# A change to a kernel

A Trainium2 kernel in raw Bass. Each change is traced through the code before it is run; then its result is given, and at the end why.

## The inputs

From the reference program:

~~~python
D_MODEL = 1024
BATCH = 1
SEQ = 512
DEPTH = 1
DEC_BATCH = 1
DEC_SEQ = 64
PAST_LEN = 512
CHUNK = 64
Q_BLOCK = 128
EPS = 1e-6
SSM_HEADS = 16
SSM_HEAD_DIM = 64
SSM_INNER = SSM_HEADS * SSM_HEAD_DIM
SSM_GROUPS = 2
SSM_STATE = 128
CONV_W = 4
CONV_DIM = SSM_INNER + 2 * SSM_GROUPS * SSM_STATE
SB_HEADS = 8
SB_HEAD_DIM = 64
SB_INNER = SB_HEADS * SB_HEAD_DIM
MEM_LEN = 256
MEM_HEADS = 4
MEM_HEAD_DIM = D_MODEL // MEM_HEADS
MOE_GROUPS = 4
EXPERTS_PER_GROUP = 4
N_EXPERTS = MOE_GROUPS * EXPERTS_PER_GROUP
TOP_K_INNER = 2
D_FF_EXPERT = 512
IN_SIZES = (SSM_INNER, CONV_DIM, SSM_HEADS, SB_INNER, SB_INNER, SB_INNER, D_MODEL, D_MODEL)
IN_COLS = sum(IN_SIZES)
kernel_name = "hybrid_ssd_stickbreak_hmoe_stream_step"
~~~

The reference program's inputs, by name, type and shape:

~~~text
x_prompt: float32 [1, 512, 1024]
x_sample: float32 [1, 64, 1024]
cache_sb_k: float32 [1, 1, 512, 8, 64]
cache_sb_v: float32 [1, 1, 512, 8, 64]
state_ssm: float32 [1, 1, 16, 64, 128]
state_conv: float32 [1, 1, 3, 1536]
cache_mem_k: float32 [1, 1, 256, 4, 256]
cache_mem_v: float32 [1, 1, 256, 4, 256]
mem_prompt: float32 [1, 256, 1024]
norm_mix: float32 [1, 1024]
w_in: float32 [1, 1024, 6160]
conv_w: float32 [1, 4, 1536]
conv_b: float32 [1, 1536]
dt_bias: float32 [1, 16]
a_log: float32 [1, 16]
d_skip: float32 [1, 16]
ssm_norm: float32 [1, 1024]
w_ssm_br: float32 [1, 1024, 1024]
w_sb_br: float32 [1, 512, 1024]
w_out: float32 [1, 1024, 1024]
norm_mem_q: float32 [1, 1024]
norm_mem_kv: float32 [1, 1024]
w_mem_q: float32 [1, 1024, 1024]
w_mem_kv: float32 [1, 1024, 2048]
w_mem_o: float32 [1, 1024, 1024]
norm_ffn: float32 [1, 1024]
w_group_router: float32 [1, 1024, 4]
w_expert_router: float32 [1, 1024, 16]
w_gate_e: float32 [1, 16, 1024, 512]
w_up_e: float32 [1, 16, 1024, 512]
w_down_e: float32 [1, 16, 512, 1024]
norm_final: float32 [1024]
~~~

## The kernel

This version passes the check below. Parts that the changes do not touch are left out, as marked.

~~~python
from contextlib import ExitStack
import numpy as np
import concourse.bass as bass
from concourse import mybir
F32 = mybir.dt.float32
F32R = mybir.dt.float32r
U32 = mybir.dt.uint32
BF16 = mybir.dt.bfloat16
ACT = mybir.ActivationFunctionType
ALU = mybir.AluOpType
AX = mybir.AxisListType
P = 128
D = 1024
KD = D // P
LP, LS = 512, 64
T = LP + LS
CH = [(0, 128), (128, 128), (256, 128), (384, 128), (512, 64)]
NC_ = len(CH)
# ... lines 19 to 22 left out
NE, FF, TOPG, EPG = 16, 512, 4, 4
CONV_C = 12
EPS = 1e-6
TS = NC_ * P
CAP = NC_ * P
BIG = 1.0e30
# ... lines 29 to 35 stand in the diff
        self.nc, self.words, self.at, self.count = nc, words, 0, 0
        self.base = -(-nc.sbuf_base // 32) * 32
        self.offset, self.twin = {}, {}
    def mark(self):
        return self.at
    def back(self, at):
        self.at = at
    def flat(self, n, dtype=F32):
        n += -n % 8
        self.count += 1
        t = self.nc.alloc_sbuf_tensor_at(f"buf{self.count}", [P, n * (1 if dtype is F32 else 2)], dtype,
                                         offset=self.base + 4 * self.at)
        self.offset[t.name] = (self.base + 4 * self.at, n)
        self.at += n
        assert self.at <= self.words, (self.at, self.words)
        return t
    def view(self, *shape):
        return shaped(self.flat(int(np.prod(shape))), shape)
    def half(self, *shape):
        return shaped(self.flat((int(np.prod(shape)) + 1) // 2, BF16), shape)
# ... lines 56 to 64 left out
        return bass.AP(tensor=self.twin[name], offset=ap.offset, ap=ap.ap)
# ... lines 66 to 72 left out
def bc(ap, shape):
    return ap.to_broadcast(list(shape))
def encoder_step(nc, I, O):
    ctx = ExitStack()
    with ctx:
        sem_names = []
        def sem(name):
            assert name not in sem_names
            sem_names.append(name)
            return ctx.enter_context(nc.semaphore(name))
        WORDS = 53200
        A = Arena(nc, WORDS)
        r32 = A.rounded
        ps = ctx.enter_context(nc.psum_tensor("ps", [P, 8 * 512], F32))
        bank = lambda b, n=1: ps[:, b * 512:(b + n) * 512]
# ... lines 88 to 93 left out
        X = A.view(NC_, D)
# ... lines 95 to 97 left out
        HT, HT_F, HT_END = A.guarded(KD, T)
        IDENT = A.view(P)
# ... lines 100 to 103 left out
        VT = A.view(100)
# ... lines 105 to 107 left out
        RI = A.view(24)
# ... lines 109 to 111 left out
        G_MIX, G_MKV, G_SSM, G_MQ, G_FFN = (VT[:, 8 * i:8 * i + 8] for i in range(5))
# ... lines 113 to 115 left out
        ring = A.mark()
        RAW = [A.view(WT) for _ in range(NRAW)]
        HI = [A.view(WT) for _ in range(NHI)]
        A.back(ring)
        MSLOT = [A.view(WT) for _ in range(6)]
# ... lines 121 to 130 stand in the diff
        spot = A.mark()
        A.back(base)
        HI_MO = [A.view(WT)]
        A.back(spot - KD * ML)
        HI_MO.append(A.view(WT))
        YSBT = A.view(4, T)
        mix = A.mark()
        VEC = A.view(P)
        CTXR = A.view(P)
        KR = A.view(NC_, 512)
# ... lines 141 to 148 left out
        PKR = A.view(4, 512)
# ... lines 150 to 204 left out
        MKV = A.view(2, 2 * D)
        MC = A.view(2, 2, D)
        late = A.mark()
        KM = A.view(2, KD, ML)
        MTH = A.view(KD, ML)
        A.back(late + 2 * KD * ML)
        PX = [A.view(ML) for _ in range(2)]
        PT = [A.view(2, T) for _ in range(2)]
        NM = A.view(20)
        RS = A.view(20)
        RR = A.view(20)
# ... lines 216 to 224 stand in the diff
        ECAP = A.view(NE)
        W4 = A.view(4)
        TW = A.half(NC_, NE, 5)
        LG = A.view(NC_, 20)
        MX, SM, PSEL, MA, MB, EX, DEN, GA, GB_, RF = (A.view(NC_) for _ in range(10))
        E4, EQ, OHG, LSEL, OH1, L2, OH2 = (A.view(NC_, 4) for _ in range(7))
        TSTR_B, ONES_B = A.half(P), A.half(P)
        MK = A.half(NC_, NE)
        assert A.at <= late
        A.back(late)
        A.view(NC_, D)
        YO = [A.view(D) for _ in range(2)]
# ... lines 237 to 243 stand in the diff
        CNT = A.view(NE)
        TMP, TMP2, DW, POSP, POSM = (A.view(NC_, NE) for _ in range(5))
        R1F, R2F = A.view(NC_), A.view(NC_)
        R12 = A.view(2, NC_)
# ... lines 248 to 252 left out
        TWO = A.half(NC_, 5)
# ... lines 254 to 256 left out
        assert A.at <= late + NC_ * D
# ... lines 258 to 263 left out
        ah_ready, al_ready = sem("ah_ready"), sem("al_ready")
# ... lines 265 to 267 left out
        late_stored = sem("late_stored")
# ... lines 269 to 273 left out
        ss_ready, rl_ready, ri_ready, xn_ready, tp_psum, ht_ready = (
            sem(n) for n in ("ss_ready", "rl_ready", "ri_ready", "xn_ready", "tp_psum", "ht_ready"))
        N_A, N_G, N_I, N_F = 0, 7, 12, 17
# ... lines 277 to 306 left out
        for n, (parts, _) in enumerate(tiles):
# ... lines 308 to 323 left out
        def split_low(dve, n):
            dve.wait_ge(wh_ready, n + 1)
            raw = tile_view(RAW[n % NRAW], n)
            nc.vector.tensor_tensor(r32(raw), raw, w_hi(n), ALU.subtract).then_inc(wl_ready, 1)
        A_HT, A_YSB, A_ZS, A_MG, A_MT, A_HT2, A_OT = 0, 5, 6, 14, 22, 23, 28
        def act_high(hi, src):
            nc.scalar.copy(r32(hi), src).then_inc(ah_ready, 1)
        def act_low(dve, count, src, hi):
            dve.wait_ge(ah_ready, count)
            nc.vector.tensor_tensor(r32(src), src, r32(hi), ALU.subtract).then_inc(al_ready, 1)
# ... lines 334 to 352 left out
        mkv_psum, mkv_rows, km_psum, km_ready = (sem(n) for n in ("mkv_psum", "mkv_rows", "km_psum", "km_ready"))
# ... lines 354 to 357 left out
        mo_psum, x2_ready = sem("mo_psum"), sem("x2_ready")
        retire = {}
        for first, count, psum, groups in ((W_K, 4, kv_psum, NC_), (W_Q, 2, q_psum, 2), (W_X, 6, xb_psum, 2),
                                           (W_Z, 4, zt_psum, 2), (W_DT, 1, dt_psum, 1), (W_O, 4, wo_psum, NC_),
                                           (W_KV, 8, mkv_psum, 2), (W_MQ, 4, q_psum, 2), (W_MO, 4, mo_psum, NC_)):
            for j in range(count):
                retire[first + j] = (psum, groups * (j + 1) + (Q_MEM if first == W_MQ else 0))
        for c in range(KD):
            retire[W_M + 2 * c] = (gb_psum, c + 1)
            retire[W_M + 2 * c + 1] = (sb_psum, c + 1)
        conv_step = sem("conv_step")
# ... lines 369 to 375 stand in the diff
        (gt_psum, gt_ready, ew_used, sg_ready, he_ready, het_psum, het_ready, yo_ready) = (
            sem(n) for n in ("gt_psum", "gt_ready", "ew_used", "sg_ready", "he_ready", "het_psum", "het_ready",
                             "yo_ready"))
        fin_loaded = [sem(f"fin_loaded{i}") for i in range(2)]
# ... lines 380 to 389 left out
        def out_dma(eng, dst, src, done=out_stored):
            eng.dma_start(dst, src).then_inc(done, 16)
            if done is out_stored:
                stored[0] += 1
        def norm_stat(i, src, n, scratch):
            sl = slice(i, i + 1)
            nc.scalar.activation(scratch[:n, :], src, ACT.Square, accum_out=SS[:n, sl]).then_inc(ss_ready, 1)
            nc.scalar.wait_ge(ss_ready, i + 1)
            nc.scalar.activation(RL[:n, sl], SS[:n, sl], ACT.Ln, scale=1.0 / D, bias=CST[:n, 0:1]).then_inc(rl_ready, 1)
            nc.scalar.wait_ge(rl_ready, i + 1)
            nc.scalar.activation(RI[:n, sl], RL[:n, sl], ACT.Exp, scale=-0.5).then_inc(ri_ready, 1)
        def norm_scale(dve, i, src, n, dst, reused):
            dve.wait_ge(ri_ready, i + 1)
            if reused:
                dve.wait_ge(tp_psum, i - 1)
            nc.vector.tensor_scalar(dst, src, RI[:n, i:i + 1], None, ALU.mult).then_inc(xn_ready, 1)
        def norm_banks(i, b0):
            return bank(b0 + 2 * (i % 2), 2).rearrange("p (c n) -> p c n", c=KD)
        def norm_turn(pe, i, src, n, b0):
            pe.wait_ge(xn_ready, i + 1)
            if i >= 2:
                pe.wait_ge(ht_ready, i - 1)
            for c in range(KD):
                last = nc.tensor.transpose(norm_banks(i, b0)[:, c, 0:n], src[:, c * P:(c + 1) * P], IDENT[:n, :n])
            last.then_inc(tp_psum, 1)
        def norm_gain(dve, i, gain, n, b0, dst):
            dve.wait_ge(tp_psum, i + 1)
            nc.vector.tensor_tensor(dst, norm_banks(i, b0)[:, :, 0:n], bc(gain.unsqueeze(2), [P, KD, n]),
                                    ALU.mult).then_inc(ht_ready, 1)
# ... lines 419 to 437 left out
        def one_hot(dve, e, buf):
            nc.vector.tensor_tensor(buf, bc(IOTA.unsqueeze(1), [P, NC_, P]),
                                    bc(POSB[:, :, e:e + 1], [P, NC_, P]), ALU.is_equal).then_inc(g_ready, 1)
        def row_index(dve, e0, e1):
            slots = bank(7)[:, 5 * e0:5 * e1].rearrange("p (e n) -> p e n", n=5)
            go(dve, nc.vector.tensor_copy(TMP2[:, 0, e0:e1], slots[:, :, 0]))
            nc.vector.scalar_tensor_tensor(out=IDX.bitcast(U32)[:, e0:e1], in0=TMP2[:, 0, e0:e1], scalar=float(P),
                                           in1=slots[:, :, 1], op0=ALU.mult, op1=ALU.add).then_inc(idx_ready, 1)
        def route_dve(dve):
# ... lines 447 to 453 left out
            dve.wait_ge(route_const, 4)
# ... lines 455 to 477 left out
            dve.wait_ge(tp_psum, N_I + NC_)
# ... lines 479 to 484 left out
            dve.wait_ge(g_psum, 1)
# ... lines 486 to 488 left out
            dve.wait_ge(g_psum, 2)
            row_index(dve, 1, 3)
        def gate_columns(dve):
# ... lines 492 to 503 left out
            b16 = lambda a: bc(a.unsqueeze(2), [P, NC_, NE])
            go(dve, v.tensor_tensor(DW, S1, b16(GA), ALU.mult))
            go(dve, v.tensor_tensor(TMP, S2, b16(GB_), ALU.mult))
            go(dve, v.tensor_tensor(DW, DW, TMP, ALU.add))
            go(dve, v.tensor_copy(TW[:, :, :, 2], DW))
            go(dve, v.tensor_tensor(DW, DW, TW[:, :, :, 2], ALU.subtract))
            go(dve, v.tensor_copy(TW[:, :, :, 3], DW))
            go(dve, v.tensor_tensor(TW[:, :, :, 4], DW, TW[:, :, :, 3], ALU.subtract))
            route_steps["gates"] = route_count[0]
        def gates_out(dve, e0, e1):
            v = nc.vector
            slots = bank(7)[:, 5 * e0:5 * e1].rearrange("p (e n) -> p e n", n=5)
            go(dve, v.tensor_copy(GATE[:, e0:e1], slots[:, :, 2]))
            go(dve, v.tensor_tensor(GATE2[:, e0:e1], GATE[:, e0:e1], slots[:, :, 3], ALU.add))
# ... lines 518 to 526 stand in the diff
            gates_out(dve, *GROUPS[g])
        def rows_step(dve):
            v = nc.vector
            go(dve, v.tensor_copy(POSP, bank(7)[:, 128:208].rearrange("p (c e) -> p c e", c=NC_)))
# ... lines 531 to 535 left out
            go(dve, v.scalar_tensor_tensor(out=POSP, in0=TMP2, scalar=float((NE - 1) * P), in1=POSP, op0=ALU.mult, op1=ALU.add))
            go(dve, v.tensor_tensor(POSP, POSP, bc(ECAP.unsqueeze(1), [P, NC_, NE]), ALU.add))
            for s_, r, i in ((S1, R1F, 0), (S2, R2F, 1)):
                go(dve, v.tensor_tensor(TMP, POSP, s_, ALU.mult))
                go(dve, v.tensor_reduce(r, TMP, AX.X, ALU.add))
                go(dve, v.tensor_copy(R12[:, i, :].bitcast(U32), r))
            go(dve, v.tensor_reduce(FLAG[:, 0:1], CNT, AX.X, ALU.max))
            v.tensor_copy(FLAG[:, 1:2].bitcast(U32), FLAG[:, 0:1]).then_inc(idx_ready, 1)
        def router_scores(pe, m):
            t0, n = CH[m]
# ... lines 546 to 549 left out
            pe.wait_ge(ht_ready, N_I + m + 1)
# ... lines 551 to 554 left out
        def slot_rows(pe, e, buf, c0, c1):
            for c in range(NC_):
                last = nc.tensor.matmul(bank(7)[:, 5 * e + c0:5 * e + c1], buf[0:CH[c][1], c, :],
                                        TW[0:CH[c][1], c, e, c0:c1], start=(c == 0), stop=(c == NC_ - 1))
            return last
        def route_pe(pe):
# ... lines 561 to 569 left out
            slot_rows(pe, 0, GM[0], 0, 2).then_inc(g_psum, 1)
            pe.wait_ge(g_ready, 3)
            slot_rows(pe, 1, GM[1], 0, 2)
            slot_rows(pe, 2, GM[2], 0, 2).then_inc(g_psum, 1)
            pe.wait_ge(idx_ready, 2)
        def route_gates(pe):
            pe.wait_ge(route, route_steps["gates"])
# ... lines 577 to 592 stand in the diff
                E_TILES.append(w[:, h * nk:(h + 1) * nk, :])
        expert_tiles("w_gate_e", 0)
        for e in range(NE):
            expert_tiles("w_up_e", e)
            if e + 1 < NE:
                expert_tiles("w_gate_e", e + 1)
            expert_tiles("w_down_e", e)
        NT = len(E_TILES)
        def used(name, e):
            return first_half[name, e] + 2
        def e_view(buf, t):
            return buf.rearrange("p (k f) -> p k f", k=E_TILES[t].shape[1])
        def e_raw(t):
            return e_view(MSLOT[t % NMRAW], t)
# ... lines 607 to 610 left out
        def expert_high(act, t):
            if t >= NT:
                return
            if t >= NMHI:
                act.wait_ge(ew_used, t - NMHI + 1)
            act.wait_ge(mring_loaded[t % NMRAW], 16 * (t // NMRAW + 1))
            nc.scalar.copy(e_hi(t), e_raw(t)).then_inc(wh_ready, 1)
        def expert_low(dve, t):
            if t >= NT:
                return
            dve.wait_ge(wh_ready, len(tiles) + t + 1)
            nc.vector.tensor_tensor(e_lo(t), e_raw(t), e_hi(t), ALU.subtract).then_inc(wl_ready, 1)
        A_E = A_OT + KD
        def a_tokens(e):
            return A_E + (1 if e == 0 else 2 * e)
# ... lines 626 to 631 stand in the diff
            sp.wait_ge(mo_psum, 4 * NC_)
# ... lines 633 to 654 stand in the diff
                for c in range(4):
                    last = nc.tensor.matmul(bank(5 + h), het[:, c, :], w[:, c, 512 * h:512 * (h + 1)],
                                            start=(c == 0), stop=(c == 3))
            return last
        def half_rows(pe, t, b, gth, gtl, h):
            pe.wait_ge(wl_ready, len(tiles) + t + 1)
            for i in range(4):
                k = 4 * h + i
                for j, (a, w) in enumerate(((gth, e_hi(t)), (gth, e_lo(t)), (gtl, e_hi(t)))):
                    last = nc.tensor.matmul(bank(b), r32(a[:, k, :]), w[:, i, :], start=(k == 0 and j == 0),
                                            stop=(k == KD - 1 and j == 2))
            last.then_inc(ew_used, 1)
        def half_down(pe, t, heth, hetl, h):
            pe.wait_ge(wl_ready, len(tiles) + t + 1)
            for c in range(2):
                for i in range(2):
                    k = 2 * h + i
                    for j, (a, w) in enumerate(((heth, e_hi(t)), (heth, e_lo(t)), (hetl, e_hi(t)))):
                        last = nc.tensor.matmul(bank(5 + c), r32(a[:, k, :]), w[:, i, 512 * c:512 * (c + 1)],
                                                start=(k == 0 and j == 0), stop=(k == 3 and j == 2))
            last.then_inc(ew_used, 1)
        def experts_pe(pe):
# ... lines 677 to 706 stand in the diff
                for h in range(2):
                    half_down(pe, first_half["w_down_e", e] + h, HETH[e % 2], HET[e % 2], h)
                if e < len(GROUPS):
                    route_group(pe, e)
        def experts_act(act):
            def silu(e):
                act.wait_ge(ew_used, used("w_gate_e", e))
                if e:
# ... lines 715 to 771 stand in the diff
                dve.wait_ge(sg_ready, e + 1)
                dve.wait_ge(ew_used, used("w_up_e", e))
# ... lines 774 to 781 stand in the diff
                if e == 0:
                    dve.wait_ge(g_psum, 3)
# ... lines 784 to 796 stand in the diff
                    pool.wait_ge(idx_ready, e + 1)
                for g, (e0, _) in enumerate(GROUPS):
                    if e == e0:
                        pool.wait_ge(idx_ready, 4 + 2 * g)
                if e >= NXG:
                    pool.wait_ge(gt_psum, e - NXG + 1)
                pool.indirect_dma_start(XG[e % NXG], None, hn_rows,
# ... lines 804 to 810 stand in the diff
                    for j in range(1, NC_):
                        body(e, j)
                        eng.wait_ge(y_stored[0], 16 * (NE // 2) + nth(e, j, 16))
        def nth(e, j, k=1):
            return e * (k * (NC_ - 1)) + k * j
        def oview(i):
            return OSLOT[i].rearrange("p (k f) -> p k f", f=FF if i < 2 else D)
        def ew(e, j, i):
            return NT + nth(e, j, 3) - 2 + i
# ... lines 820 to 829 stand in the diff
            pe = nc.tensor
            pe.wait_ge(g_ready, NE + nth(e, j, 3))
            for c in range(NC_):
                n = CH[c][1]
                last = pe.matmul(bank(7)[:, 0:5], GM[0][0:n, c, :], TWO[0:n, c, :], start=(c == 0), stop=(c == NC_ - 1))
# ... lines 835 to 841 stand in the diff
            pe.wait_ge(he_ready, NE + nth(e, j))
            turn_hidden(HE).then_inc(het_psum, 1)
            pe.wait_ge(het_ready, nth(e, j))
            expert_down(HET[0], oview(2)).then_inc(ew_used, 1)
        def overflow_dve(e, j):
            dve = nc.vector
            dve.tensor_scalar(PC.unsqueeze(2), POSM[:, :, bass.ds(e, 1)], -float(P * j), None, ALU.add).then_inc(g_ready, 1)
            dve.tensor_copy(TWO.unsqueeze(2), TW[:, :, bass.ds(e, 1), :]).then_inc(g_ready, 1)
# ... lines 850 to 865 stand in the diff
            dve.wait_ge(het_psum, NE + nth(e, j))
            dve.tensor_copy(HET[0], bank(4).rearrange("p (c n) -> p c n", c=4)).then_inc(het_ready, 1)
        def overflow_act(e, j):
            act = nc.scalar
# ... lines 870 to 883 stand in the diff
                    overflow_sp(e)
        def moe_pool(pool):
            pool.wait_ge(mo_psum, 1)
            pool.iota(IOTA, [[1, P]], base=0, channel_multiplier=0, allow_small_or_imprecise_dtypes=True).then_inc(route_const, 1)
            pool.iota(ECAP, [[P, NE]], base=0, channel_multiplier=0, allow_small_or_imprecise_dtypes=True).then_inc(route_const, 1)
            for i in range(4):
                last = pool.memset(W4[:, i:i + 1], float(8 >> i))
            last.then_inc(route_const, 1)
            for c in range(NC_):
                pool.memset(TW[:, c, :, 0], float(c))
            pool.iota(TW[:, :, :, 1], [[0, NC_], [0, NE]], base=0, channel_multiplier=1,
# ... lines 895 to 901 stand in the diff
                    for j in range(1, NC_):
                        overflow_pool(e, j)
                        pool.wait_ge(y_stored[0], 16 * (NE // 2) + nth(e, j, 16))
            for i in range(2):
                pool.wait_ge(y_stored[i], 16 * (NE // 2))
# ... lines 907 to 910 left out
            for m, (t0, n) in enumerate(CH):
                pool.wait_ge(fin_ready, m + 1)
                dst = O["y_prompt"][0, t0:t0 + n, :] if m < 4 else O["y_sample"][0]
                out_dma(pool, dst, X[:n, m, :], late_stored)
        def gather_results(pool, rows):
            for m, (t0, n) in enumerate(CH):
                if m >= 2:
                    pool.wait_ge(x3_ready, m - 1)
                for i in range(2):
                    pool.indirect_dma_start(XG[2 * (m % 2) + i][:n, :], None, rows,
                                            bass.IndirectOffsetOnAxis(ap=R12.bitcast(U32)[:n, i, m:m + 1], axis=0)
                                            ).then_inc(fin_loaded[m % 2], 16)
        def moe_act(act):
            for t in range(NMHI):
                expert_high(act, t)
            act.wait_ge(route, route_exps)
            nc.scalar.activation(E4, E4, ACT.Exp).then_inc(route_exp, 1)
            nc.scalar.activation(EX, EX, ACT.Exp).then_inc(route_exp, 1)
            act.wait_ge(idx_ready, 2)
            experts_act(act)
            act.wait_ge(y_stored[0], 16 * (NE // 2))
            overflow(act, overflow_act)
            exp_and_ln()
            for m, (_, n) in enumerate(CH):
                act.wait_ge(x3_ready, m + 1)
                norm_stat(N_F + m, X[:n, m, :], n, SQ2)
        def moe_dve(dve):
# ... lines 938 to 944 stand in the diff
                nc.vector.scalar_tensor_tensor(out=X[:n, m, :], in0=X[:n, m, :], scalar=RI[:n, 17 + m:18 + m], in1=NF[:n, :],
                                               op0=ALU.mult, op1=ALU.mult).then_inc(fin_ready, 1)
            for m, (_, n) in enumerate(CH):
                dve.wait_ge(fin_loaded[m % 2], 32 * (m // 2 + 1))
                nc.vector.tensor_tensor(X[:n, m, :], X[:n, m, :], XG[2 * (m % 2)][:n, :], ALU.add).then_inc(y1_sum, 1)
                dve.wait_ge(y1_sum, m + 1)
                nc.vector.tensor_tensor(X[:n, m, :], X[:n, m, :], XG[2 * (m % 2) + 1][:n, :], ALU.add).then_inc(x3_ready, 1)
# ... lines 952 to 961 left out
        def _(sp):
            xr = I["x_prompt"][0].rearrange("(m p) d -> p m d", p=P)
            def load_rows(dst):
                for m in range(4):
                    sp.dma_start(dst[:, m, :], xr[:, m, :]).then_inc(x_loaded[m], 16)
                sp.dma_start(dst[:LS, 4, :], I["x_sample"][0]).then_inc(x_loaded[4], 16)
            def load(n):
                if n >= NRAW:
                    sp.wait_ge(*retire[n - NRAW])
                for k0, src in tiles[n][0]:
                    sp.dma_start(tile_view(RAW[n % NRAW], n)[:, k0:k0 + src.shape[1], :], src).then_inc(ring_loaded[n % NRAW], 16)
# ... lines 973 to 975 left out
            for m in range(2):
                sp.dma_start(MR[:, m, :], I["mem_prompt"][0, m * P:(m + 1) * P, :]).then_inc(mem_loaded[m], 16)
            load(2)
            load(3)
            sp.dma_start(PVR, I["cache_sb_v"][0, 0].rearrange("(c p) h d -> p c (h d)", p=P)).then_inc(past_loaded, 16)
            sp.wait_ge(xn_ready, 7)
            sp.dma_start(PKR, I["cache_sb_k"][0, 0].rearrange("(c p) h d -> p c (h d)", p=P)).then_inc(past_loaded, 16)
            for n in range(4, W_X + 4):
                load(n)
            sp.wait_ge(ysb_ready, 5)
            sp.wait_ge(out_stored, 16 * KV_STORES)
# ... lines 987 to 990 left out
            sp.wait_ge(gb_psum, KD)
# ... lines 992 to 994 left out
            sp.wait_ge(mg_ready, KD)
            sp.wait_ge(wo_psum, 4 * NC_)
            sp.dma_start(MC[:, 0], I["cache_mem_k"][0, 0].rearrange("(m p) h d -> p m (h d)", p=P)).then_inc(memc_loaded, 16)
            sp.dma_start(MC[:, 1], I["cache_mem_v"][0, 0].rearrange("(m p) h d -> p m (h d)", p=P)).then_inc(memc_loaded, 16)
# ... lines 999 to 1001 left out
            sp.wait_ge(out_stored, 16 * MIX_STORES)
            sp.wait_ge(late_stored, 16 * (4 + NC_))
        @block.gpsimd
        def _(pool):
            rows = [("norm_mix", 0), ("norm_mem_kv", 8), ("ssm_norm", 16), ("norm_mem_q", 24), ("norm_ffn", 32),
# ... lines 1007 to 1010 left out
            pool.dma_start(VEC[52:100, :], I["conv_w"][0].rearrange("j (c p) -> (j c) p", p=P)).then_inc(vec_loaded, 16)
            pool.dma_start(CTXR[0:36, :], I["state_conv"][0, 0].rearrange("j (c p) -> (j c) p", p=P)).then_inc(vec_loaded, 16)
            for i, name in enumerate(("dt_bias", "a_log", "d_skip")):
                pool.dma_start(HCOL[0:NH, i:i + 1], I[name].rearrange("a h -> h a")).then_inc(vec_loaded, 16)
            pool.dma_start(WR[:, :, 0:4], I["w_group_router"][0].rearrange("(k p) n -> p k n", p=P)).then_inc(wr_loaded, 16)
            pool.dma_start(WR[:, :, 4:20], I["w_expert_router"][0].rearrange("(k p) n -> p k n", p=P)).then_inc(wr_loaded, 16)
# ... lines 1017 to 1058 left out
            for v in range(10):
# ... lines 1060 to 1065 left out
                nc.gpsimd.tensor_tensor(DX, XC[:, 4 * g:4 * g + 4, c * P:(c + 1) * P],
                                        bc(DP[:, 4 * g:4 * g + 4].unsqueeze(2), [P, 4, P]),
                                        ALU.mult).then_inc(dx_ready, 1)
# ... lines 1069 to 1071 left out
            for t in range(4):
                pool.wait_ge(mkv_rows, 4 * (t + 1))
                name = ("mem_k_prompt", "mem_v_prompt")[t // 2]
                dst = O[name][0, 0].rearrange("(m p) h d -> p m (h d)", p=P)[:, :, 512 * (t % 2):512 * (t % 2) + 512]
# ... lines 1076 to 1083 left out
        def act_ht(i):
            t0, n = CH[i]
            nc.scalar.wait_ge(ht_ready, i + 1)
# ... lines 1087 to 1090 left out
        def _(act):
# ... lines 1092 to 1208 left out
            for t in range(8):
# ... lines 1210 to 1217 left out
                if 2 <= t < NC_ + 2:
                    t0, n = CH[t - 2]
# ... lines 1220 to 1244 left out
        def _(dve):
# ... lines 1246 to 1253 left out
            for i in range(len(srcA) + 1):
                if i == 3:
                    split_low(dve, 0)
                if i < len(srcA):
                    src, n = srcA[i]
# ... lines 1259 to 1261 left out
                if i >= 3:
                    t0, n = CH[i - 3]
# ... lines 1264 to 1302 left out
            nc.vector.tensor_copy(SELP[0:NH], bc(IDENT[0:NH, 0:NH].unsqueeze(2), [NH, NH, HD])).then_inc(vec_ready, 1)
            for i in range(CONV_C):
# ... lines 1305 to 1308 left out
                nc.vector.tensor_copy(xr[:, 515:518].unsqueeze(2), ctxv).then_inc(conv_step, 1)
# ... lines 1310 to 1313 left out
                nc.vector.tensor_scalar(cv[:, 0:579], xr[:, 0:579], CW[:, 0, i:i + 1], CB[:, i:i + 1],
                                        ALU.mult, ALU.add).then_inc(conv_step, 1)
# ... lines 1316 to 1341 left out
            nc.vector.tensor_scalar(DTA[0:NH, :], DTT[0:NH, :], HCOL[0:NH, 3:4], -1.0, ALU.mult, ALU.mult).then_inc(dve_dt, 1)
            dve.wait_ge(dve_dt, 5)
            nc.vector.tensor_tensor_scan(CUM[0:NH, :], RST[0:NH, :], DTA[0:NH, :], 0.0, ALU.mult, ALU.add).then_inc(dve_dt, 1)
            dve.wait_ge(dve_dt, 6)
            last_cum = CUM[0:NH, :].rearrange("p (c t) -> p c t", t=P)[:, :, P - 1:P]
            nc.vector.tensor_tensor(DIAG[0:NH], bc(IDENT[0:NH, 0:NH].unsqueeze(1), [NH, NC_, NH]),
                                    bc(last_cum, [NH, NC_, NH]), ALU.mult).then_inc(dve_dt, 1)
# ... lines 1349 to 1356 left out
            nc.vector.tensor_tensor(TE, p7(160), CR, ALU.subtract).then_inc(pre_dve, 1)
            dve.wait_ge(pre_act, 2)
            nc.vector.tensor_tensor(WRW, DR, TE, ALU.mult).then_inc(pre_dve, 1)
# ... lines 1360 to 1383 left out
            for v in range(10):
# ... lines 1385 to 1391 left out
                nc.vector.tensor_tensor(SEG[v % 2], SEG[v % 2], bc(CBM[v % 2].unsqueeze(1), [P, 8, P]),
                                        ALU.mult).then_inc(m_ready, 1)
# ... lines 1394 to 1397 left out
                nc.vector.tensor_tensor(T1[v % 2].rearrange("p j t -> p (j t)"), bank(4), ECS,
                                        ALU.mult).then_inc(t1_done, 1)
                hs = HS[:, sq, g, :].rearrange("p (h q) -> p h q", h=8)
                nc.vector.tensor_tensor(hs, hs, bc(CD[:, c, 8 * g:8 * g + 8].unsqueeze(2), [P, 8, HD]),
                                        ALU.mult).then_inc(h_dec, 1)
# ... lines 1403 to 1421 left out
                nc.vector.tensor_tensor(zv, zv, t1[:, :, 0:n], ALU.mult).then_inc(yz_done, 1)
# ... lines 1423 to 1431 left out
            for i in range(KD):
                nc.vector.scalar_tensor_tensor(out=ZS[:, i, :], in0=ZS[:, i, :], scalar=G_SSM[:, i:i + 1], in1=RB,
                                               op0=ALU.mult, op1=ALU.mult).then_inc(yn_ready, 1)
# ... lines 1435 to 1437 left out
            for c in range(KD):
# ... lines 1439 to 1441 left out
                nc.vector.tensor_tensor(halves(M1[c % 2]), pair(4), halves(GS[c % 2]), ALU.mult).then_inc(m1_done, 1)
                dve.wait_ge(sb_psum, c + 1)
                dve.wait_ge(gb_ready, c + 1)
                nc.vector.tensor_tensor(halves(MG[:, c, :]), pair(6), halves(GB[c % 2]), ALU.mult).then_inc(m2_done, 1)
# ... lines 1446 to 1465 left out
            for t in range(8):
# ... lines 1467 to 1470 left out
                if 1 <= t < NC_ + 1:
                    t0, n = CH[t - 1]
                    norm_gain(dve, N_G + t - 1, G_MQ, n, 4, HT[:, :, t0:t0 + n])
                if 2 <= t < NC_ + 2:
                    t0, n = CH[t - 2]
# ... lines 1476 to 1484 left out
            def pt_out(a):
                h, m = divmod(a, 5)
                t0, n = CH[m]
# ... lines 1488 to 1498 left out
            for a in range(20):
# ... lines 1500 to 1503 left out
                nc.vector.tensor_reduce(NM[:n, a:a + 1], bank(a % 2)[:n, 0:ML], AX.X, ALU.max, negate=True).then_inc(nm_ready, 1)
# ... lines 1505 to 1509 left out
                nc.vector.tensor_scalar(PX[a % 2][:n, :], PX[a % 2][:n, :], RR[:n, a:a + 1], None, ALU.mult).then_inc(pn_ready, 1)
            pt_out(19)
            out_low(MH - 1)
            split_low(dve, W_MO + 2)
            split_low(dve, W_MO + 3)
# ... lines 1515 to 1524 stand in the diff
                    xv = X[:n, m, 256 * t:256 * (t + 1)]
                    nc.vector.tensor_tensor(xv, xv, bank((4 * m + t) % 3)[:n, 0:256], ALU.add).then_inc(x2_ready, 1)
                    if m and t == 0:
                        ffn_scale(m - 1)
# ... lines 1529 to 1552 left out
        def _(pe):
# ... lines 1554 to 1556 left out
            nc.tensor.transpose(bank(7)[:, 128:164], CTXR[0:36, :], IDENT[0:36, 0:36]).then_inc(vec_psum, 1)
# ... lines 1558 to 1560 left out
            for i in range(20):
# ... lines 1562 to 1564 left out
                if t == 0:
                    pe.wait_ge(al_ready, A_HT + (m + 1 if m < 4 else 5))
# ... lines 1567 to 1569 left out
            for i in range(4):
                if i % 2 == 0:
                    pe.wait_ge(wl_ready, W_Q + i // 2 + 1)
                if i < 2:
                    pe.wait_ge(ht_ready, 7)
                else:
                    pe.wait_ge(q_ready, i - 1)
                tproj(2 * (i % 2), W_Q + i // 2, (i % 2) * P, HTH, HT).then_inc(q_psum, 1)
            pe.wait_ge(kv_rows, 20)
            pe.wait_ge(past_loaded, 32)
            for b in range(9):
                if b >= 4:
                    pe.wait_ge(kt_ready, b - 3)
                rows = KR[:, b, :] if b < 4 else PKR[:, b - 4, :] if b < 8 else KR[:, 4, :]
# ... lines 1584 to 1650 left out
            for i in range(CONV_C):
# ... lines 1652 to 1658 left out
                tproj(2 * (i % 2), W_X + i // 2, (i % 2) * P, HTH, HT).then_inc(xb_psum, 1)
            for i in range(KD):
# ... lines 1661 to 1666 left out
                tproj(2 * (i % 2), W_Z + i // 2, (i % 2) * P, HTH, HT).then_inc(zt_psum, 1)
# ... lines 1668 to 1674 left out
            for s in range(2):
                nc.tensor.transpose(bank(6)[0:36, P * s:P * (s + 1)], TAIL[:, s].rearrange("p j c -> p (j c)"),
                                    IDENT).then_inc(dp_psum, 1)
            pe.wait_ge(wl_ready, W_DT + 1)
            pe.wait_ge(zt_ready, 7)
            tproj(0, W_DT, 0, HTH, HT).then_inc(dt_psum, 1)
# ... lines 1681 to 1802 left out
            for b in range(4):
# ... lines 1804 to 1806 left out
                src = MKV[:, m, 0:D] if s == 0 else MC[:, 0, m, :]
# ... lines 1808 to 1820 left out
            def mscores(a):
                h, m = divmod(a, 5)
                t0, n = CH[m]
# ... lines 1824 to 1897 left out
~~~

## The check

Each version is built for the chip and then run in the instruction-level simulator with its race detector on. The run must end, and the outputs must be finite and agree with the reference within bounds. A version can fail by a data race, a semaphore race, a deadlock, NaN or inf, wrong values, a read of memory that it has not written, or a refusal by the build. The simulator fills memory that was never written with NaN and refuses most reads of bytes that still belong to an earlier tile. The race detector takes semaphore waits and drains, with what follows from them, as order. Queue order serves between TensorE's matmuls and transposes, except in the row-tile case below; on another engine it does not order a compute instruction's write after an earlier compute instruction's read, whatever the distance. It also counts as data races, when nothing orders them, two engines on one PSUM bank and 32-partition quadrant, reads included; two matmuls from different row tiles of one tiling mode into one bank and quadrant; and two Pool instructions in which different Q7 cores both read or both write the same 16 partitions, the cores being counted from each operand's start partition. A wait on an engine's compute instruction covers its earlier compute instructions. Most reads of SBUF or PSUM bytes last written under another tensor's name are refused, padding included.

## Change 1, to the kernel above

~~~diff
--- before.py
+++ after.py
@@ -29,7 +29,7 @@
 C_Z, C_X, C_DT, C_Q, C_K, C_V, C_GS, C_GB = 0, 1024, 2560, 2576, 3088, 3600, 4112, 5136
 NRAW, NHI = 4, 2
 WT = 2048
-NMRAW, NMHI = 8, 4
+NMRAW, NMHI = 8, 6
 NXG = 4
 class Arena:
     def __init__(self, nc, words):
@@ -121,10 +121,6 @@
         A.back(ring)
         OSLOT = [A.view(2 * WT) for _ in range(3)]
         base = A.mark()
-        A.back(NC_ * D)
-        GM_B = [A.half(NC_, P) for _ in range(3)]
-        assert A.at <= NC_ * D + KD * T
-        A.back(base)
         XN = [A.view(D) for _ in range(2)]
         SQ = A.view(D)
         MT = A.view(KD, ML)
@@ -216,9 +212,14 @@
         A.back(late)
         XNR = A.view(NC_, D)
         A.back(base)
-        MSLOT += [A.view(WT) for _ in range(NMRAW + NMHI - 6)]
+        MSLOT += [A.view(WT) for _ in range(6)]
+        spot = A.mark()
+        A.back(NC_ * D)
+        MSLOT += [A.view(WT) for _ in range(2)]
+        A.back(spot)
         XG = [A.view(D) for _ in range(NXG)]
         GT = [A.view(KD, P) for _ in range(2)]
+        GF = GT[0].rearrange("p k n -> p (k n)")
         GTH = [A.view(KD, P) for _ in range(2)]
         HET = [A.view(4, P) for _ in range(2)]
         IOTA = A.half(P)
@@ -237,7 +238,7 @@
         S1, S2 = A.view(NC_, NE), A.view(NC_, NE)
         A.back(late)
         NF = A.view(D)
-        GM = [A.half(NC_, P) for _ in range(3)] + GM_B
+        GM = [A.half(NC_, P) for _ in range(3)]
         POSB = A.half(NC_, NE)
         SG, HE = A.view(FF), A.view(FF)
         HETH = [A.view(4, P) for _ in range(2)]
@@ -369,7 +370,7 @@
         wr_loaded, hn_stored = sem("wr_loaded"), sem("hn_stored")
         lg_psum, route, route_exp, pos_psum, g_ready, g_psum = (
             sem(n) for n in ("lg_psum", "route", "route_exp", "pos_psum", "g_ready", "g_psum"))
-        route_const, idx_ready, nf_loaded = sem("route_const"), sem("idx_ready"), sem("nf_loaded")
+        route_const, idx_ready, gains_loaded = sem("route_const"), sem("idx_ready"), sem("gains_loaded")
         mring_loaded = [sem(f"mring_loaded{i}") for i in range(NMRAW)]
         xg_loaded = [sem(f"xg_loaded{i}") for i in range(NXG)]
         y_stored = [sem(f"y_stored{i}") for i in range(2)]
@@ -518,9 +519,7 @@
             v.tensor_tensor(GATE[:, e0:e1], GATE2[:, e0:e1], slots[:, :, 4], ALU.add).then_inc(idx_ready, 1)
         def group_one_hots(dve, g):
             for e in range(*GROUPS[g]):
-                if e >= 6:
-                    dve.wait_ge(g_psum, 3 + (e - 6) // 3)
-                one_hot(dve, e, GM[e % 6])
+                one_hot(dve, e, GM[e % 3])
         def group_out(dve, g):
             dve.wait_ge(g_psum, 4 + g)
             row_index(dve, *GROUPS[g])
@@ -577,16 +576,16 @@
             for e in range(3):
                 last = slot_rows(pe, e, GM[e], 2, 5)
             last.then_inc(g_psum, 1)
-        GROUPS = ((3, 6), (6, 9), (9, 12), (12, 16))
+        GROUPS = ((3, 6), (6, 9), (9, 12), (12, 14), (14, 16))
         def route_group(pe, g):
             for e in range(*GROUPS[g]):
                 pe.wait_ge(g_ready, e + 1)
-                last = slot_rows(pe, e, GM[e % 6], 0, 5)
+                last = slot_rows(pe, e, GM[e % 3], 0, 5)
             last.then_inc(g_psum, 1)
         E_TILES = []
         first_half = {}
         def expert_tiles(name, e):
-            w = I[name][0, e].rearrange("(k p) f -> p k f", p=P)
+            w = I[name][0, e].rearrange("(p k) f -> p k f", p=P)
             nk = w.shape[1] // 2
             first_half[name, e] = len(E_TILES)
             for h in range(2):
@@ -626,6 +625,8 @@
         def a_hidden(e):
             return A_E + (2 * e + 3 if e + 1 < NE else 2 * e + 2)
         def experts_sp(sp):
+            sp.wait_ge(mo_psum, 1)
+            sp.dma_start(GF, I["norm_ffn"].to_broadcast([P, D])).then_inc(gains_loaded, 16)
             for m, (t0, n) in enumerate(CH):
                 sp.wait_ge(xn_ready, N_I + m + 1)
                 sp.dma_start(hn_rows[t0:t0 + n, :], XNR[:n, m, :]).then_inc(hn_stored, 16)
@@ -633,22 +634,25 @@
             for t in range(NT):
                 if t == 6:
                     sp.wait_ge(ht_ready, N_I + NC_)
+                    sp.wait_ge(xg_loaded[0], 16)
                 if t >= NMRAW:
                     sp.wait_ge(ew_used, t - NMRAW + 1)
                 sp.dma_start(e_raw(t), E_TILES[t]).then_inc(mring_loaded[t % NMRAW], 16)
                 if t == 20:
-                    sp.dma_start(NF, I["norm_final"].rearrange("(a d) -> a d", a=1).to_broadcast([P, D])).then_inc(nf_loaded, 16)
+                    sp.dma_start(NF, I["norm_final"].rearrange("(a d) -> a d", a=1).to_broadcast([P, D])).then_inc(gains_loaded, 16)
         def turn_tokens(src):
+            rows = src.rearrange("t (p k) -> t k p", k=KD)
             for c in range(KD):
-                last = nc.tensor.transpose(bank(0, 2)[:, c * P:(c + 1) * P], src[:, c * P:(c + 1) * P], IDENT)
+                last = nc.tensor.transpose(bank(0, 2)[:, c * P:(c + 1) * P], rows[:, c, :], IDENT)
             return last
         def expert_rows(b, gt, w):
             for k in range(KD):
                 last = nc.tensor.matmul(bank(b), gt[:, k, :], w[:, k, :], start=(k == 0), stop=(k == KD - 1))
             return last
         def turn_hidden(he):
+            rows = he.rearrange("t (p k) -> t k p", k=4)
             for c in range(4):
-                last = nc.tensor.transpose(bank(4)[:, c * P:(c + 1) * P], he[:, c * P:(c + 1) * P], IDENT)
+                last = nc.tensor.transpose(bank(4)[:, c * P:(c + 1) * P], rows[:, c, :], IDENT)
             return last
         def expert_down(het, w):
             for h in range(2):
@@ -677,30 +681,33 @@
             def turn(e):
                 pe.wait_ge(xg_loaded[e % NXG], 16 * (e // NXG + 1))
                 if e:
-                    pe.wait_ge(gt_ready, e)
+                    pe.wait_ge(al_ready, a_tokens(e - 1))
                 turn_tokens(XG[e % NXG]).then_inc(gt_psum, 1)
-            def rows(name, e, b):
-                for h in range(2):
-                    half_rows(pe, first_half[name, e] + h, b, GTH[e % 2], GT[e % 2], h)
+            def rows(name, e, b, h):
+                half_rows(pe, first_half[name, e] + h, b, GTH[e % 2], GT[e % 2], h)
             turn(0)
             pe.wait_ge(al_ready, a_tokens(0))
-            rows("w_gate_e", 0, 2)
+            rows("w_gate_e", 0, 2, 0)
+            rows("w_gate_e", 0, 2, 1)
             for e in range(NE):
                 if e + 1 < NE:
                     turn(e + 1)
                 if e:
                     pe.wait_ge(he_ready, e)
-                rows("w_up_e", e, 3)
+                rows("w_up_e", e, 3, 0)
+                rows("w_up_e", e, 3, 1)
                 if e + 1 < NE:
                     pe.wait_ge(al_ready, a_tokens(e + 1))
                     pe.wait_ge(sg_ready, e + 1)
-                    rows("w_gate_e", e + 1, 2)
+                    rows("w_gate_e", e + 1, 2, 0)
                 if e == 0:
                     route_gates(pe)
                 pe.wait_ge(he_ready, e + 1)
                 if e:
                     pe.wait_ge(al_ready, a_hidden(e - 1))
                 turn_hidden(HE).then_inc(het_psum, 1)
+                if e + 1 < NE:
+                    rows("w_gate_e", e + 1, 2, 1)
                 pe.wait_ge(al_ready, a_hidden(e))
                 if e:
                     pe.wait_ge(yo_ready, e)
@@ -715,57 +722,54 @@
                     act.wait_ge(he_ready, e)
                 nc.scalar.activation(SG, bank(2), ACT.Silu).then_inc(sg_ready, 1)
             def tokens_high(e):
-                act.wait_ge(gt_ready, e + 1)
-                act_high(GTH[e % 2], GT[e % 2])
+                act.wait_ge(gt_psum, e + 1)
+                if e >= 2:
+                    act.wait_ge(ew_used, used("w_up_e", e - 2))
+                act_high(GTH[e % 2], bank(0, 2).rearrange("p (c n) -> p c n", c=KD))
             tokens_high(0)
-            expert_high(act, 4)
             silu(0)
-            expert_high(act, 5)
             for e in range(NE):
                 if e + 1 < NE:
                     tokens_high(e + 1)
                 t = 6 + 6 * e
-                for i in range(3):
+                for i in range(2):
                     expert_high(act, t + i)
+                act.wait_ge(het_psum, e + 1)
+                if e >= 2:
+                    act.wait_ge(ew_used, used("w_down_e", e - 2))
+                act_high(HETH[e % 2], bank(4).rearrange("p (c n) -> p c n", c=4))
+                expert_high(act, t + 2)
                 if e + 1 < NE:
                     silu(e + 1)
-                act.wait_ge(het_psum, e + 1)
-                act_high(HETH[e % 2], bank(4).rearrange("p (c n) -> p c n", c=4))
-                for i in range(3, 5):
+                for i in range(3, 6):
                     expert_high(act, t + i)
                 act.wait_ge(ew_used, used("w_down_e", e))
+                if e >= 2:
+                    act.wait_ge(y_stored[e % 2], 16 * (e // 2))
                 if e == 0:
                     act.wait_ge(idx_ready, 3)
                 for g, (e0, _) in enumerate(GROUPS):
                     if e == e0:
                         act.wait_ge(idx_ready, 5 + 2 * g)
-                if e >= 2:
-                    act.wait_ge(y_stored[e % 2], 16 * (e // 2))
                 nc.scalar.activation(YO[e % 2], bank(5, 2), ACT.Copy, scale=GATE[:, e:e + 1]).then_inc(yo_ready, 1)
                 act.wait_ge(yo_ready, e + 1)
                 act.dma_start(y_rows[e * P:(e + 1) * P, :], YO[e % 2]).then_inc(y_stored[e % 2], 16)
-                expert_high(act, t + 5)
         def experts_dve(dve):
-            def tokens(e):
-                dve.wait_ge(gt_psum, e + 1)
-                if e >= 2:
-                    dve.wait_ge(ew_used, used("w_up_e", e - 2))
-                gain_tokens(GT[e % 2]).then_inc(gt_ready, 1)
-            expert_low(dve, 0)
-            expert_low(dve, 1)
-            tokens(0)
-            act_low(dve, a_tokens(0), GT[0], GTH[0])
-            expert_low(dve, 2)
+            def tokens_low(e):
+                dve.wait_ge(ah_ready, a_tokens(e))
+                nc.vector.tensor_tensor(r32(GT[e % 2]), bank(0, 2).rearrange("p (c n) -> p c n", c=KD), r32(GTH[e % 2]),
+                                        ALU.subtract).then_inc(al_ready, 1)
+            for t in range(3):
+                expert_low(dve, t)
+            tokens_low(0)
             expert_low(dve, 3)
             gate_columns(dve)
             expert_low(dve, 4)
             for e in range(NE):
                 t = 6 + 6 * e
                 if e + 1 < NE:
-                    tokens(e + 1)
+                    tokens_low(e + 1)
                 expert_low(dve, t - 1)
-                if e + 1 < NE:
-                    act_low(dve, a_tokens(e + 1), GT[(e + 1) % 2], GTH[(e + 1) % 2])
                 expert_low(dve, t)
                 if 1 <= e <= len(GROUPS):
                     group_out(dve, e - 1)
@@ -774,8 +778,6 @@
                 if e:
                     dve.wait_ge(het_psum, e)
                 nc.vector.tensor_tensor(HE, bank(3), SG, ALU.mult).then_inc(he_ready, 1)
-                expert_low(dve, t + 1)
-                expert_low(dve, t + 2)
                 dve.wait_ge(ah_ready, a_hidden(e))
                 nc.vector.tensor_tensor(r32(HET[e % 2]), bank(4).rearrange("p (c n) -> p c n", c=4), r32(HETH[e % 2]),
                                         ALU.subtract).then_inc(al_ready, 1)
@@ -784,13 +786,10 @@
                     gates_out(dve, 0, 3)
                 if e < len(GROUPS):
                     group_one_hots(dve, e)
-                expert_low(dve, t + 3)
-                expert_low(dve, t + 4)
-                if e == 5:
+                for i in range(1, 5):
+                    expert_low(dve, t + i)
+                if e == len(GROUPS) + 1:
                     rows_step(dve)
-        def gain_tokens(dst):
-            return nc.vector.tensor_tensor(dst, bank(0, 2).rearrange("p (c n) -> p c n", c=KD),
-                                           bc(G_FFN.unsqueeze(2), [P, KD, P]), ALU.mult)
         def experts_pool(pool):
             for e in range(NE):
                 if e < 2:
@@ -804,7 +803,7 @@
                                         bass.IndirectOffsetOnAxis(ap=IDX.bitcast(U32)[:, e:e + 1], axis=0)
                                         ).then_inc(xg_loaded[e % NXG], 16)
         def overflow(eng, body):
-            eng.wait_ge(idx_ready, 12)
+            eng.wait_ge(idx_ready, 14)
             count = eng.value_load(FLAG[0:1, 1:2].bitcast(U32), min_val=0, max_val=T)
             with eng.If(count > P):
                 with eng.Fori(0, NE) as e:
@@ -820,10 +819,10 @@
         def overflow_sp(e):
             nc.sync.wait_ge(y_stored[0], 16 * (NE // 2) + nth(e, 0, 16))
             for i, name in enumerate(("w_gate_e", "w_up_e", "w_down_e")):
-                nc.sync.dma_start(oview(i), I[name][0, bass.ds(e, 1)].rearrange("a (k p) f -> p (a k) f", p=P)
+                nc.sync.dma_start(oview(i), I[name][0, bass.ds(e, 1)].rearrange("a (p k) f -> p (a k) f", p=P)
                                   ).then_inc(mring_loaded[0], 16)
         def overflow_pool(e, j):
-            nc.gpsimd.wait_ge(idx_ready, 12 + nth(e, j, 4))
+            nc.gpsimd.wait_ge(idx_ready, 14 + nth(e, j, 4))
             nc.gpsimd.indirect_dma_start(XG[0], None, hn_rows, bass.IndirectOffsetOnAxis(ap=IDXO.bitcast(U32), axis=0)
                                          ).then_inc(xg_loaded[0], 16)
         def overflow_pe(e, j):
@@ -835,7 +834,7 @@
             last.then_inc(g_psum, 1)
             pe.wait_ge(xg_loaded[0], 16 * (NE // NXG) + nth(e, j, 16))
             turn_tokens(XG[0]).then_inc(gt_psum, 1)
-            pe.wait_ge(gt_ready, NE + nth(e, j))
+            pe.wait_ge(gt_ready, nth(e, j))
             pe.wait_ge(mring_loaded[0], 16 * (-(-NT // NMRAW)) + e * 48 + 48)
             expert_rows(2, GT[0], oview(0)).then_inc(ew_used, 1)
             expert_rows(3, GT[0], oview(1)).then_inc(ew_used, 1)
@@ -850,16 +849,16 @@
             dve.wait_ge(g_ready, NE + nth(e, j, 3) - 1)
             dve.tensor_tensor(GM[0], bc(IOTA.unsqueeze(1), [P, NC_, P]), bc(PC.unsqueeze(2), [P, NC_, P]),
                               ALU.is_equal).then_inc(g_ready, 1)
-            dve.wait_ge(g_psum, 7 + nth(e, j))
+            dve.wait_ge(g_psum, 8 + nth(e, j))
             dve.tensor_copy(SLOTO, bank(7)[:, 0:5]).then_inc(idx_ready, 1)
-            dve.wait_ge(idx_ready, 9 + nth(e, j, 4))
+            dve.wait_ge(idx_ready, 11 + nth(e, j, 4))
             dve.tensor_tensor(GATEO[:, 0:1], SLOTO[:, 2:3], SLOTO[:, 3:4], ALU.add).then_inc(idx_ready, 1)
-            dve.wait_ge(idx_ready, 10 + nth(e, j, 4))
+            dve.wait_ge(idx_ready, 12 + nth(e, j, 4))
             dve.tensor_tensor(GATEO[:, 1:2], GATEO[:, 0:1], SLOTO[:, 4:5], ALU.add).then_inc(idx_ready, 1)
             dve.scalar_tensor_tensor(out=IDXO.bitcast(U32), in0=SLOTO[:, 0:1], scalar=float(P), in1=SLOTO[:, 1:2],
                                      op0=ALU.mult, op1=ALU.add).then_inc(idx_ready, 1)
             dve.wait_ge(gt_psum, NE + nth(e, j))
-            gain_tokens(GT[0]).then_inc(gt_ready, 1)
+            dve.tensor_copy(GT[0], bank(0, 2).rearrange("p (c n) -> p c n", c=KD)).then_inc(gt_ready, 1)
             dve.wait_ge(sg_ready, NE + nth(e, j))
             dve.wait_ge(ew_used, ew(e, j, 1))
             dve.tensor_tensor(HE, bank(3), SG, ALU.mult).then_inc(he_ready, 1)
@@ -870,14 +869,14 @@
             act.wait_ge(ew_used, ew(e, j, 0))
             act.activation(SG, bank(2), ACT.Silu).then_inc(sg_ready, 1)
             act.wait_ge(ew_used, ew(e, j, 2))
-            act.wait_ge(idx_ready, 12 + nth(e, j, 4))
+            act.wait_ge(idx_ready, 14 + nth(e, j, 4))
             act.activation(YO[0], bank(5, 2), ACT.Copy, scale=GATEO[:, 1:2]).then_inc(yo_ready, 1)
             act.wait_ge(yo_ready, NE + nth(e, j))
             act.dma_start(y_rows[bass.ds(e * P + NE * P * j, P), :], YO[0]).then_inc(y_stored[0], 16)
         def moe_sp(sp):
             experts_sp(sp)
             sp.wait_ge(ew_used, NT)
-            sp.wait_ge(idx_ready, 12)
+            sp.wait_ge(idx_ready, 14)
             count = sp.value_load(FLAG[0:1, 1:2].bitcast(U32), min_val=0, max_val=T)
             with sp.If(count > P):
                 with sp.Fori(0, NE) as e:
@@ -895,7 +894,7 @@
                       allow_small_or_imprecise_dtypes=True).then_inc(route_const, 1)
             experts_pool(pool)
             pool.wait_ge(gt_psum, NE)
-            pool.wait_ge(idx_ready, 12)
+            pool.wait_ge(idx_ready, 14)
             count = pool.value_load(FLAG[0:1, 1:2].bitcast(U32), min_val=0, max_val=T)
             with pool.If(count > P):
                 for e in range(NE):
@@ -938,7 +937,7 @@
             route_dve(dve)
             experts_dve(dve)
             overflow(dve, overflow_dve)
-            dve.wait_ge(nf_loaded, 16)
+            dve.wait_ge(gains_loaded, 32)
             def finish(m):
                 n = CH[m][1]
                 dve.wait_ge(ri_ready, N_F + m + 1)
@@ -1515,10 +1514,15 @@
             router_prepare(dve)
             def ffn_scale(m):
                 n = CH[m][1]
-                norm_scale(dve, N_I + m, X[:n, m, :], n, XNR[:n, m, :], False)
+                dve.wait_ge(ri_ready, N_I + m + 1)
+                if m == 0:
+                    dve.wait_ge(gains_loaded, 16)
+                nc.vector.scalar_tensor_tensor(out=XNR[:n, m, :], in0=X[:n, m, :], scalar=RI[:n, N_I + m:N_I + m + 1],
+                                               in1=GF[:n, :], op0=ALU.mult, op1=ALU.mult).then_inc(xn_ready, 1)
             def ffn_gain(m):
                 t0, n = CH[m]
-                norm_gain(dve, N_I + m, G_FFN, n, 4, HT[:, :, t0:t0 + n])
+                dve.wait_ge(tp_psum, N_I + m + 1)
+                nc.vector.tensor_copy(HT[:, :, t0:t0 + n], norm_banks(N_I + m, 4)[:, :, 0:n]).then_inc(ht_ready, 1)
             for m, (_, n) in enumerate(CH):
                 for t in range(4):
                     dve.wait_ge(mo_psum, 4 * m + t + 1)
~~~

### Trace

**Step 1. Hunks in order.**
- NMHI goes 4 to 6, so e_hi uses six slots.
- GM_B, placed at word NC_*D = 5120, is removed.
- MSLOT gets 6 views at base, then 2 views (MSLOT[12], [13]) at word 5120. GF is a view of GT[0].
- GM has 3 buffers, and nf_loaded becomes gains_loaded.
- group_one_hots and route_group use e % 3, with five GROUPS.
- Expert weights become "(p k)"; turn_tokens and turn_hidden step by 8 and 4.
- experts_sp loads GF after mo_psum 1, and t == 6 also waits for xg_loaded[0].
- PE splits gate e+1 around turn_hidden.
- ACT writes GTH straight from banks 0-1, and DVE forms GT from PSUM. gt_ready is left to overflow.
- DVE lows are reordered, and rows_step runs at e == 6. The idx_ready total is 14, g_psum 8.
- ffn_scale multiplies by GF, and ffn_gain becomes a copy into HT.

**Step 2. Weight permutation.** `rows[:, c, :]` holds columns 8p+c, and `w[p, k]` is row 8p+k. Half h covers k = 4h+i. Down uses 4p+k on both sides. The overflow weights are also "(p k)". Sums over K agree. The router still uses "(k p)" for WR, with `norm_turn` slicing `c * P`, on gained rows, so its HT has the same meaning as before.

**Step 3. Counts.** idx_ready: 2 from the first row indices, 1 from gates_out(0,3), 2 for each of 5 groups = 13, and rows_step makes 14. Group g's index is at 4+2g and its gate at 5+2g. The last group (g=4, experts 14-15) finishes at DVE e=5, and rows_step follows at e=6. g_psum: 2+1+5 = 8. Overflow waits 11, 12 and 14 plus 4 per trip match. gt_ready starts at 0, so `nth(e, j)` is right.

**Step 4. GM reuse with three buffers.** Can a one-hot overwrite a buffer that PE still reads? At e=0 DVE waits g_psum 3 before the one-hots of 3, 4, 5. At e=1 group_out(0) has waited g_psum 4, and at e=4 group_out(3) has waited 7. Each group fits three distinct buffers, and those waits cover all earlier matmuls.

**Step 5. Progress.** Tiles run gate0 0,1; up0 2,3; gate1 4,5; down0 6,7; up_e at 2+6e.
- PE consumes 4, turn_hidden, 5, 6, 7: still tile order.
- ACT at e=0: high 6 needs ew_used 1, high 7 needs 2. It then waits het_psum 1, which needs tile 4 only, whose low is already queued. High 8 needs 3, and silu(1) needs 6, where tile 5's low precedes HE on DVE. Highs 9-11 need 4, 5 and 6.
- A middle trip, e=7, shifts these by 42. At e=15 highs from 96 on return at once.
- SP's wait at t=6 for xg_loaded[0] needs the route, and the raws of ACT's highs 0-5 are issued before t=6. No cycle appears.

**Step 6. PSUM banks 0-1 and 4.** ACT reads after gt_psum, DVE after ah_ready, and the next turn(e+1) waits `al_ready, a_tokens(e)`, which follows both reads. Bank 4 is guarded by a_hidden(e-1) in the same way. Gate's accumulation in bank 2 is interrupted by a transpose into bank 4. The Trainium skill's PSUM page confines a first_mm clear to its own bank, so the partial sum survives.

**Step 7. What occupies words 5120-9216?** MSLOT[12] is [5120, 7168) and MSLOT[13] is [7168, 9216). From base, the expert buffers total: MSLOT 12288, XG 4096, GT 2048, GTH 2048, HET 1024, IOTA 64, ECAP 16, W4 8, TW 200, LG 104, ten vectors 80, seven 168, TSTR_B and ONES_B 128, MK 40 = 22312. `assert A.at <= late` gives late >= base + 22312. Above late come 5120 + 2048 (YO) + 160 (S1, S2) = 7328 words, within 53200. So base <= 23560 and ring = base - 12288 <= 11272.

Before ring stand X (5120 words), HT (4608), IDENT (128), VT (104) and RI (24). If X starts at 0, as NC_*D suggests, there is no room for a second 4608-word buffer, so the region at 5120 is HT itself. HT starts no later than 11272 - 256 - 4608 = 6408 and ends at 9728 or later. MSLOT[13] lies wholly inside it.

**Step 8. Who touches HT then?** ffn_gain writes HT after `tp_psum, N_I + m + 1`. PE's router_scores reads it after `ht_ready, N_I + m + 1`. moe_act now begins with `for t in range(NMHI): expert_high(act, t)`, six tiles. t=4 and t=5 skip the ew_used test and wait only for mring_loaded[4] and [5]. The e_hi definition is left out, but NMRAW + NMHI = 14 slots makes these MSLOT[12] and [13] in the natural order.

Do those waits imply that the router has finished? SP issues tiles 0-5 after the hn_rows stores, which wait xn_ready N_I+5, and after mo_psum 20. xn_ready precedes the last transpose, ffn_gain(4) and the router matmuls. `ht_ready, N_I + NC_` is waited only at t == 6. ACT's wait on route stands after the loop. No printed line orders ACT's write to MSLOT[12]/[13] after DVE's last HT write or PE's last HT read. Before the change, highs 4 and 5 came after tokens_high(0), thus after the route, and their slots were at base. ACT lines before moe_act are partly left out, but its FFN norm statistics must precede ffn_scale(4), so an earlier wait could not cover it.

**Step 9. GF's bytes.** GT[0] is [base+16384, base+17408). MC ends at late and MKV starts at late-8192. With late between base+22312 and about base+23600, MKV covers GT[0]. SP's write waits only `mo_psum, 1`. PE's reads of MKV are ahead of it in PE order, but the pool's stores of MKV are DMAs. Their completion wait before the new write is not printed, so this is a second, possible race. GF's readers wait `gains_loaded, 16`, and tokens_low comes after them through XG's gather.

**Step 10. Weighing.** Routing, counts, permutation and progress hold. The early hi tiles 4 and 5 lie over HT with no wait on the router. Loads are slow enough that values may survive, but the detector counts order and not time. The forecast is a data race on HT, with the GF load over MKV's stores as a weaker second. The remaining doubt is the unseen layout and ACT lines.

Verdict before the run: it fails with a data race (chance of passing: 17 in 100).

### Result

The version failed with a data race.

~~~text
RaceCondition: Single-core race (core 0)
WRITE(buf133_181) without proper synchronization with prior op READ(buf109_157) that updates late_stored to 16, but this WRITE only waited on late_stored >= 0. Both are SDMA packets (numbered per (queue, engine) ring, over the whole run, in the order their producers registered them): prior is packets on SWDGE queue 0 (qPoolDynamic) engines 0,1,2,3,4,5,6,7,8,9,10,11,12,13,14,15 (#21 on engine 0); current is packets on HWDGE queue of SP (qSPDynamicHW) engines 0,1,2,3,4,5,6,7,8,9,10,11,12,13,14,15 (#86 on engine 0): different DMA queues, and nothing but a waited semaphore orders packets across qu [cut]
Prior Instruction I-782 :  PL DMACopy wait:S[mkv_rows]>=4 out=[dt.float32@out_mem_k_prompt_set:[[1024, 128], [131072, 2], [1, 512]]] in=[dt.float32@buf109_157_set:[[4096, 128], [2048, 2], [1, 512]]] queue=qPoolDynamic mode=Copy oob_is_err=True cce_op=AluOpType.bypass single_packet=False ant_dge_precooked=False  update:S[late_stored]+=16
Current Instruction I-389 :  SP DMACopy wait:S[mo_psum]>=1 out=[dt.float32@buf133_181_set:[[1024, 128], [1, 1024]]] in=[dt.float32@in_norm_ffn_set:[[0, 128], [1, 1024]]] queue=qSPDynamicHW mode=Copy oob_is_err=True cce_op=AluOpType.bypass single_packet=False ant_dge_precooked=True  update:S[gains_loaded]+=16
~~~

## Trying a fix

Step 9 found it: SP's `GF` load (buf133, `mo_psum` 1) overwrites MKV (buf109) with nothing that orders it after the store signalling `late_stored`. Four stores make 64, which `experts_sp` must await. Step 8's early highs 4 and 5 are likely the same slip over HT; they belong after `idx_ready, 2`.

~~~diff
--- before.py
+++ after.py
@@ -627,4 +627,5 @@
         def experts_sp(sp):
             sp.wait_ge(mo_psum, 1)
+            sp.wait_ge(late_stored, 16 * 4)
             sp.dma_start(GF, I["norm_ffn"].to_broadcast([P, D])).then_inc(gains_loaded, 16)
             for m, (t0, n) in enumerate(CH):
@@ -921,5 +922,5 @@
                                             ).then_inc(fin_loaded[m % 2], 16)
         def moe_act(act):
-            for t in range(NMHI):
+            for t in range(4):
                 expert_high(act, t)
             act.wait_ge(route, route_exps)
@@ -927,4 +928,6 @@
             nc.scalar.activation(EX, EX, ACT.Exp).then_inc(route_exp, 1)
             act.wait_ge(idx_ready, 2)
+            for t in range(4, NMHI):
+                expert_high(act, t)
             experts_act(act)
             act.wait_ge(y_stored[0], 16 * (NE // 2))
~~~

A count of 64 needs all four MKV stores, because the five y stores come only after the experts. `idx_ready` 2 follows the router's matmuls, so highs 4 and 5 then find HT finished. No cycle appears: the route needs neither high, and tiles 4 and 5 are loaded before SP's wait at t == 6. The order of highs is unchanged. The left-out slot definition and layout, which could hide another overlap, remain the risk. Chance of passing: 77 in 100.

The patched version passed the check.

The pass confirms the `late_stored` wait; the patched version was not run on a chip. That wait cures the reported race and gives up any overlap of the `GF` load with the stores. No run tested either hunk alone, so the pass does not show that the second was needed; that hunk rests on a guess at the left-out `e_hi` and slot layout. It keeps six high slots but gives up making highs 4 and 5 during the route.

## Why change 1 failed

The deciding rule is in the message: between DMA queues only a waited semaphore gives order. The Trainium skill's DMA page agrees that the full completion count is what orders DMAs. Formerly DVE's `gain_tokens` wrote these bytes first, after the Pool's gather. On a chip nothing guarantees the order either (not run there).

The trace in hindsight. Step 9 found the reported pair, and its layout bounds recount correctly (22312, 16384, 23600). It called the race only "possible" because the completion wait was not printed.

Step 10 is false in making the `GF` load "a weaker second": that is the race reported. Step 5 is false that het_psum 1 "needs tile 4 only": DVE issues lows 5 and 6 before HE, so highs 5 and 6 are needed too. Both are queued earlier on ACT, and the step's conclusion stands.

Step 8's `HT` overlap rests on the omitted `e_hi`. Its claim that an earlier wait "could not cover it" does not follow: a left-out ACT wait between the last FFN norm statistic and `moe_act` could. No run reported this race. The patched version puts highs 4 and 5 after `idx_ready` 2, which would order them if the overlap is real.

To carry over. When a write is added or moved earlier in a buffer laid over an older one, list every reader of the old bytes, outgoing DMA stores included, and find what orders each store before it, such as a wait on the store's completion semaphore. A wait on compute progress covers them only if that compute itself is ordered after their completion.
